# A change to a kernel

A Trainium2 kernel in Tile. Each change is traced through the code before it is run; then its result is given, and at the end why.

## The inputs

From the reference program:

~~~python
D_MODEL = 1024
BATCH = 1
SEQ = 1024
DEPTH = 1
DEC_BATCH = 8
DEC_SEQ = 16
PAST_LEN = 512
CHUNK = 64
MIX_WIDTH = D_MODEL
DN_WIDTH = MIX_WIDTH // 2
DN_HEADS = 4
DN_HEAD_DIM = DN_WIDTH // DN_HEADS
CONV_WIDTH = 4
CONV_CH = 3 * DN_WIDTH
POOL_WIDTH = MIX_WIDTH - DN_WIDTH
POOL_WINDOWS = (2, 4, 8, 16)
POOL_GROUPS = len(POOL_WINDOWS)
POOL_GROUP_DIM = POOL_WIDTH // POOL_GROUPS
POOL_HIST = max(POOL_WINDOWS) - 1
D_FF = 2816
N_IN = 4 * DN_WIDTH + 2 * DN_HEADS + POOL_WIDTH
EPS = 1e-6
kernel_name = "hybrid_deltanet_pool_macaron_step"
_drawn_inputs = setup_inputs
def setup_inputs(seed: int = 0) -> dict:
    key = jax.random.key(seed)
    ks = jax.random.split(key, 24)
    f32 = jnp.float32
    nrm = lambda k, shape, s: jax.random.normal(k, shape, f32) * s
    dt = jnp.exp(jax.random.uniform(ks[10], (DEPTH, DN_HEADS), f32, np.log(1e-3), np.log(1e-1)))
    return {
        "x_prompt": nrm(ks[0], (BATCH, SEQ, D_MODEL), 1.0),
        "x_sample": nrm(ks[1], (DEC_BATCH, DEC_SEQ, D_MODEL), 1.0),
        "state_delta": nrm(ks[2], (DEPTH, DEC_BATCH, DN_HEADS, DN_HEAD_DIM, DN_HEAD_DIM), 0.05),
        "state_conv": nrm(ks[3], (DEPTH, DEC_BATCH, CONV_WIDTH - 1, CONV_CH), 1.0),
        "state_pool": nrm(ks[4], (DEPTH, DEC_BATCH, POOL_HIST, POOL_WIDTH), 1.0),
        "norm_ffn1": 1.0 + nrm(ks[5], (DEPTH, D_MODEL), 0.02),
        "w_ffn1_gate": nrm(ks[6], (DEPTH, D_MODEL, D_FF), D_MODEL ** -0.5),
        "w_ffn1_up": nrm(ks[7], (DEPTH, D_MODEL, D_FF), D_MODEL ** -0.5),
        "w_ffn1_down": nrm(ks[8], (DEPTH, D_FF, D_MODEL), D_FF ** -0.5),
        "norm_mix": 1.0 + nrm(ks[9], (DEPTH, D_MODEL), 0.02),
        "w_in": nrm(ks[11], (DEPTH, D_MODEL, N_IN), D_MODEL ** -0.5),
        "conv_w": nrm(ks[12], (DEPTH, CONV_WIDTH, CONV_CH), CONV_WIDTH ** -0.5),
        "a_log": jnp.log(jax.random.uniform(ks[13], (DEPTH, DN_HEADS), f32, 1.0, 16.0)),
        "dt_bias": dt + jnp.log(-jnp.expm1(-dt)),
        "o_norm": 1.0 + nrm(ks[14], (DEPTH, DN_HEAD_DIM), 0.02),
        "w_pool": nrm(ks[15], (DEPTH, POOL_GROUPS, POOL_GROUP_DIM, POOL_GROUP_DIM), POOL_GROUP_DIM ** -0.5),
        "pool_scale": 1.0 + nrm(ks[16], (DEPTH, POOL_WIDTH), 0.02),
        "w_out": nrm(ks[17], (DEPTH, MIX_WIDTH, D_MODEL), MIX_WIDTH ** -0.5),
        "norm_ffn2": 1.0 + nrm(ks[18], (DEPTH, D_MODEL), 0.02),
        "w_ffn2_gate": nrm(ks[19], (DEPTH, D_MODEL, D_FF), D_MODEL ** -0.5),
        "w_ffn2_up": nrm(ks[20], (DEPTH, D_MODEL, D_FF), D_MODEL ** -0.5),
        "w_ffn2_down": nrm(ks[21], (DEPTH, D_FF, D_MODEL), D_FF ** -0.5),
        "norm_final": 1.0 + nrm(ks[22], (D_MODEL,), 0.02),
    }
def setup_inputs(seed=0):
    import zlib
    import numpy as np
    out = dict(_drawn_inputs(seed))
    spreads = {}
    factors = {'norm_ffn1': 4.562,
     'o_norm': 8.0,
     'pool_scale': 5.667,
     'norm_ffn2': 8.0,
     'norm_final': 2.812}
    for name, (base, spread) in spreads.items():
        noise = np.random.default_rng([zlib.crc32(name.encode()), seed]).standard_normal(out[name].shape)
        drawn = base * np.exp(spread * noise) if base else spread * noise
        out[name] = __import__('jax').numpy.asarray(drawn.astype(out[name].dtype))
    for name, factor in factors.items():
        out[name] = (out[name] * factor).astype(out[name].dtype)
    return out
~~~

## The kernel

This version passes the check below. Parts that the changes do not touch are left out, as marked.

~~~python
from contextlib import ExitStack
import concourse.bass as bass
import concourse.tile as tile
from concourse import mybir
from concourse._compat import with_exitstack
F32 = mybir.dt.float32
F32R = mybir.dt.float32r
AF = mybir.ActivationFunctionType
ALU = mybir.AluOpType
AX = mybir.AxisListType
P = 128
PRIO = 0
D = 1024
KT = D // P
DFF = 2816
NF = DFF // P
SEQ = 1024
NB, NS = 8, 16
TOK = SEQ + NB * NS
NH = 4
EPS = 1e-6
CHUNKS = [(0, 512), (512, 320), (832, 320)]
HIST = 15
WINS = (2, 4, 8, 16)
C_ID, C_TRI, C_STRIL, C_TRIS, C_STRILS, C_BLK, C_M16, C_M32, C_M64, C_NBLK, C_LOW, C_LOWS = [i * P for i in range(12)]
C_E16 = 12 * P
C_IND = C_E16 + 16
C_REC = C_IND + 8
C_END = C_REC + 64
@with_exitstack
def trunk(ctx: ExitStack, tc: tile.TileContext, xin, s0, convst, poolst, cm_in, vec_in, small_in,
# ... lines 32 to 34 left out
    V, A, G, T, SY = nc.vector, nc.scalar, nc.gpsimd, nc.tensor, nc.sync
    class Products:
        t = 0.0
        def put(self, r, time):
            self.t += time
        def matmul(self, out, lhs, rhs, **k):
            n = 1
            for d in out.shape[1:]:
                n *= d
            self.put(nc.tensor.matmul(out, lhs, rhs, **k),
                     n / 2400 + .003 if lhs.dtype == F32R else max(n, lhs.shape[-1]) / 600)
        def transpose(self, out, lhs, rhs):
            self.put(nc.tensor.transpose(out, lhs, rhs), out.shape[-1] / 1200)
    T = Products()
    const = ctx.enter_context(tc.tile_pool(name="const", bufs=1, side="left"))
    psum = ctx.enter_context(tc.tile_pool(name="psum", bufs=2, space=bass.MemoryType.PSUM))
    main = ctx.enter_context(tc.tile_pool(name="main", bufs=1, side="left"))
    uid = [0]
    def nm(s):
        uid[0] += 1
        return f"{s}_{uid[0]}"
    def pt(tag, shape=None):
        t = psum.tile([P, 512], F32, tag=tag, name=nm("ps_" + tag))
        return t
    vec = const.tile([P, 32 + 48 + 8 + 1], F32, tag="vec", name="vec")
    SY.dma_start(vec, vec_in)
    ident = const.tile([P, P], F32, tag="ident", name="ident")
    ones = const.tile([P, P], F32, tag="ones", name="ones")
    V.memset(ones, 1.0)
    epst = const.tile([P, 1], F32, tag="epst", name="epst")
# ... lines 65 to 67 left out
    SIZE = {f"A{i}": 2048 for i in range(7)} | {f"B{i}": 2560 for i in range(7)} | {f"R{i}": 1024 for i in range(4)}
    SIZE |= {"Q": 2048} | {f"O{i}": 1024 for i in range(7)}
    SIZE |= {f"x{c}{i}": KT // 2 * n for c, (_, n) in enumerate(CHUNKS) for i in range(2)}
    def region(tag, dt=F32):
        return main.tile([P, SIZE[tag]], dt, tag=tag, name=nm(tag))
    for tag in SIZE:
        region(tag)
    X = [None] * 3
    def x_new(c):
        X[c] = [region(f"x{c}{i}").rearrange("p (k n) -> p k n", k=KT // 2) for i in range(2)]
    def x_dma(c, dram, back=False):
        o, n = CHUNKS[c][0] * KT, KT // 2 * CHUNKS[c][1]
        for i in range(2):
            t, d = X[c][i].rearrange("p k n -> p (k n)"), dram[:, o + i * n:o + (i + 1) * n]
            SY.dma_start(d if back else t, t if back else d)
    def xk(c, k):
        return X[c][k // 4][:, k % 4, :]
    class Slots:
        def __init__(self):
            self.mem, self.n = {}, {}
        def place(self, t, *items):
            o = 0
            for tag, cols, bufs in items:
                for _ in range(bufs):
                    self.mem.setdefault(tag, []).append(t[:, o:o + cols])
                    o += cols
            assert o <= t.shape[-1], (o, items)
        def get(self, tag, *dims, slot=None):
            ring = self.mem[tag]
            if slot is None:
                slot = self.n.get(tag, 0)
                self.n[tag] = slot + 1
            size = 1
            for d in dims:
                size *= d
            t = ring[slot % len(ring)][:, :size]
            if len(dims) == 2:
                t = t.rearrange("p (a b) -> p a b", a=dims[0])
            if len(dims) == 3:
                t = t.rearrange("p (a b c) -> p a b c", a=dims[0], b=dims[1])
            return t
    W = {}
    pending = []
    def pace(ins):
        if pending:
            with tc.issue_after(ins):
                pending.pop(0)()
    def weights(raws, splits):
        W.update(raws=raws, splits=splits, i=0)
    def load_unit(src, e=None):
        i = W["i"]
        W["i"] += 1
        m = src.shape[-1]
        raw = region(W["raws"][i % len(W["raws"])])[:, :m]
        pace(SY.dma_start(raw, src).ins)
        hi, lo = [region(t, F32R)[:, :m] for t in W["splits"][i % len(W["splits"])]]
        A.copy(hi, raw)
        (e or V).tensor_sub(lo, raw, hi.bitcast(F32))
        return [t.rearrange("p (k c) -> p k c", c=P) for t in (hi, lo)]
    def load_mix(src, kind):
        with tc.high_priority(offset=300):
            return load_unit(src, G if kind in "o" else V)
    def mm3(out, whi, wlo, mhi, mlo, start, stop):
        T.matmul(out, whi, mhi, start=start, stop=False)
        T.matmul(out, whi, mlo, start=False, stop=False)
        T.matmul(out, wlo, mhi, start=False, stop=stop)
    def rstd_parts(c, tmp, r, fast=True):
        o, n = CHUNKS[c]
        acc = None
        for k in range(KT):
            s = tmp("nacc" if k == 0 else "nsq")[:, :n]
            A.activation(s, xk(c, k), AF.Square)
            if acc is None:
                acc = s
            else:
                V.tensor_add(acc, acc, s)
        if fast:
            yield
            yield from rstd_rest(n, acc, r)
        else:
            ss = pt("d")[:, :n]
            T.matmul(ss, ones, acc, start=True, stop=True)
            A.activation(r, ss, AF.Sqrt, bias=epst, scale=1.0 / D)
            V.reciprocal(r, r)
    def rstd_rest(n, acc, r):
        at = [min(i, n - P) for i in range(0, n, P)]
# ... lines 154 to 156 left out
        rt = const.tile([P, 4], F32, tag="rt", name=nm("rt"), bufs=3)[:, :len(at)]
# ... lines 158 to 163 left out
        A.copy(r, pr)
    def rstd_of(c, tmp, r, fast):
        for _ in rstd_parts(c, tmp, r, fast):
            pass
        return r
    def scale_split(c, wi, hi, lo):
        for k in range(KT):
            w = vec[:, wi * 8 + k:wi * 8 + k + 1]
            A.mul(hi[k], xk(c, k), w)
            V.scalar_tensor_tensor(lo[k], xk(c, k), w, hi[k].bitcast(F32), ALU.mult, ALU.subtract)
    def h_tiles(c):
        n = CHUNKS[c][1]
        t = [region(f"A{i}", F32R).rearrange("p (k n) -> p k n", n=n) for i in range(4)]
        return [[t[2 * j + k // 4][:, k % 4, :] for k in range(KT)] for j in range(2)]
    PAIRS = ((256, "A", (0, 0)), (320, "B", (1, 2)))
    STEPS = "B11 B21 T2 T1 T3 T4 B22".split()
    def halves(p):
        n, _, cs = PAIRS[p]
        return [[X[c][i][:, :, j * n:(j + 1) * n] if p == 0 else X[c][i] for i in range(2)] for j, c in enumerate(cs)]
    def operands(p, wi, RS):
        n, reg, cs = PAIRS[p]
        ns = Slots()
        op, turn = {}, [0]
        def split(name, src):
            t = region(f"{reg}{STEPS.index(name)}", F32R)[:, :8 * n].rearrange("p (s k n) -> p s k n", s=2, k=4)
            A.copy(t[:, 0], src)
            turn[0] += 1
            e = V if (name in ("B11", "T1") if RS else turn[0] % 2) else G
            e.tensor_sub(t[:, 1], src, t[:, 0].bitcast(F32))
            op[name] = [[t[:, s, k, :] for k in range(4)] for s in range(2)]
        def norm(c):
            m = CHUNKS[c][1]
            r = RS.get(c)
            if r is None:
                if not ns.mem:
                    ns.place(region(f"{reg}6"), ("nacc", 512, 1), ("nsq", 512, 2), ("r", 512, 1))
                r = ns.get("r", m)
                for _ in rstd_parts(c, lambda tag: ns.get(tag, 512), r):
                    yield op
            for k in range(KT):
                V.scalar_tensor_tensor(xk(c, k), xk(c, k), vec[:, wi * 8 + k:wi * 8 + k + 1], r, ALU.mult, ALU.mult)
                if k == 3:
                    yield op
            yield op
        (l1, l2), (r1, r2) = halves(p)
        for c in cs[:1 + p]:
            yield from norm(c)
        split("B11", l1)
        V.tensor_sub(l1, l1, r1)
        yield op
        split("T1", l1)
        yield op
        split("B21", l2)
        V.tensor_sub(r1, r2, r1)
        yield op
        split("B22", r2)
        yield op
        V.scalar_tensor_tensor(r2, l1, -1.0, r2, ALU.mult, ALU.subtract)
        split("T2", r2)
        yield op
        split("T3", r1)
        yield op
        V.scalar_tensor_tensor(l2, r2, -1.0, l2, ALU.mult, ALU.subtract)
        split("T4", l2)
        yield op
    def plain(f, units, cs, H, RS, fs, gk):
        g, u = units
        for c in cs:
            n = CHUNKS[c][1]
            pg, pu = pt("a")[:, :n], pt("b")[:, :n]
            for ps, (whi, wlo) in ((pg, g), (pu, u)):
                for k in range(KT):
                    mm3(ps, whi[:, k, :], wlo[:, k, :], H[c][0][k], H[c][1][k], k == 0, k == KT - 1)
            sg, su, go = fs.get("sg", n), fs.get("su", n), fs.get("go", 2, n)
            V.tensor_mul(sg, pg, RS[c])
            A.activation(sg, sg, AF.Silu)
            V.tensor_mul(su, pu, RS[c])
            V.tensor_mul(sg, sg, su)
            A.copy(go[:, 0], sg)
            G.tensor_sub(go[:, 1], sg, go[:, 0].bitcast(F32))
            SY.dma_start(gk[c][f].rearrange("p (s n) -> p s n", s=2), go.bitcast(F32))
    def gate_up(p, op, fs, wg, wu, gk, beside=lambda f: None):
        n, _, cs = PAIRS[p]
        gs = Slots()
        if p == 0:
            gs.place(region("x00"), ("p1", n, 2), ("c2", n, 2), ("c3", n, 2), ("sum", 512, 1))
            gs.place(region("x01", F32R), ("go", 4 * n, 2))
        else:
            gs.place(region("x10"), ("p1", n, 2), ("c2", n, 2))
            gs.place(region("x11"), ("c3", n, 2), ("sum", 512, 1))
            for i in range(2):
                gs.place(region(f"x2{i}", F32R), ("go", 4 * n, 1))
        for i in range(4):
            gs.place(region(f"R{i}"), ("raw", 1024, 1))
        gs.place(region("Q"), ("raw", 1024, 1), ("s", 512, 2))
        ring = [0]
        def piece(*src, more=None):
            t = region(f"O{ring[0] % 7}", F32R)
            ring[0] += 1
            hi, lo = t[:, :512], t[:, 512:]
            if len(src) == 2:
                t = gs.get("s", 512)
                G.tensor_add(t, *src)
                src = [t]
            src = src[0]
            if more:
                G.tensor_add(more[0], src, more[1])
            A.copy(hi, src)
            V.tensor_sub(lo, src, hi.bitcast(F32))
            return [x.rearrange("p (k c) -> p k c", k=4) for x in (hi, lo)]
        def product(ps, w, name, start=True, stop=True):
            (whi, wlo), (hhi, hlo) = w, op[name]
            for k in range(4):
                T.matmul(ps, whi[:, k, :], hhi[k], start=start and k == 0, stop=False, skip_group_check=True)
                T.matmul(ps, whi[:, k, :], hlo[k], start=False, stop=False, skip_group_check=True)
                T.matmul(ps, wlo[:, k, :], hhi[k], start=False, stop=stop and k == 3, skip_group_check=True)
        def load(f):
            raws = gs.get("raw", 1024), gs.get("raw", 1024)
            SY.dma_start(raws[0], wg[f])
            pace(SY.dma_start(raws[1], wu[f]).ins)
            return [r[:, i * 512:(i + 1) * 512] for r in raws for i in range(2)]
        def early(f):
            g1, g2, u1, u2 = w = load(f)
            be = pt("c")[:, :n]
            sm = gs.get("sum", 512)
            product(be, piece(u1, u2, more=(sm, g1)), "T1")
            c3 = gs.get("c3", n)
            A.mul(c3, be, -1.0)
            return w, c3, sm
        def keep(f, j, go, src):
            A.copy(go[:, 2 * j], src)
            G.tensor_sub(go[:, 2 * j + 1], src, go[:, 2 * j].bitcast(F32))
            d = gk[cs[j]][f].rearrange("p (s n) -> p s n", s=2)
            SY.dma_start(d[:, :, j * n:(j + 1) * n] if p == 0 else d, go[:, 2 * j:2 * j + 2].bitcast(F32))
        def tail(f, u2, al, p1, go):
            product(al, piece(u2), "T4", False, True)
            V.scalar_tensor_tensor(p1, al, -1.0, p1, ALU.mult, ALU.mult)
            keep(f, 0, go, p1)
        last = nxt = None
        for i, f in enumerate(fs):
            al, ga = pt("a")[:, :n], pt("b")[:, :n]
            p1, c2, go = gs.get("p1", n), gs.get("c2", n), gs.get("go", 4, n)
            if i == 0:
                nxt = early(f)
            (g1, g2, u1, u2), c3, sm = nxt
            product(al, piece(g1), "B11", True, True)
            A.copy(p1, al)
            product(ga, piece(g2), "B21")
            V.tensor_add(p1, p1, ga)
            A.activation(p1, p1, AF.Silu)
            if last:
                tail(*last)
            product(al, piece(sm), "T2", False, True)
            V.tensor_sub(c2, al, c3)
            de = pt("d")[:, :n]
            product(de, piece(sm, g2), "B22")
            V.tensor_add(c2, c2, de)
            A.activation(c2, c2, AF.Silu)
            if i + 1 < len(fs):
                nxt = early(fs[i + 1])
            product(al, piece(g1, u1), "T3", False, True)
            V.tensor_sub(c3, c3, al)
            G.tensor_mul(c2, c2, c3)
            keep(f, 1, go, c2)
            last = (f, u2, al, p1, go)
            beside(f)
        tail(*last)
    def down(c, wd, home, beside, done):
        n = CHUNKS[c][1]
        cuts = [(f0, min(8, NF - f0)) for f0 in range(0, NF, 8)]
        beside = iter(beside)
        groups = [(0, 1)] + [(d,) for d in range(2, KT)]
        for ds in groups:
            ps = {d: pt("d")[:, :n] for d in ds}
            for f0, m in cuts:
                for d in ds:
                    whi, wlo = load_unit(wd[d][:, f0 * P:(f0 + m) * P])
                    for i in range(m):
                        f = f0 + i
                        mm3(ps[d], whi[:, i, :], wlo[:, i, :], home[f][:, :n], home[f][:, n:], f == 0, f == NF - 1)
                    next(beside, None)
            for d in ds:
                V.scalar_tensor_tensor(xk(c, d), ps[d], 0.5, xk(c, d), ALU.mult, ALU.add)
                if done:
                    done(d)
        for _ in beside:
            pass
    SPLITS = (("O0", "O1"), ("O2", "O3"), ("O4", "O5"))
    def half_step(wi, wg, wu, gk, early):
        first = wi == 0
        src = xin if first else x_keep
        n, reg, cs = PAIRS[1]
        weights(("R0", "R1", "R2", "R3"), SPLITS)
        fs, ns = Slots(), Slots()
        rows = []
        for i in range(6):
            t = region(f"A{i}", F32R)
            rows += [t[:, j * n:(j + 1) * n] for j in range(6)]
        H = {c: [rows[16 * j + 8 * s:16 * j + 8 * s + 8] for s in range(2)] for j, c in enumerate(cs)}
        fs.place(region("x00"), ("sg", n, 2), ("su", n, 2))
        fs.place(region("x01", F32R), ("go", 2 * n, 2))
        ns.place(region("B6"), ("nacc", 512, 1), ("nsq", 512, 2))
        rq = region("Q")
        RS = {c: rq[:, j * 512:j * 512 + n] for j, c in enumerate(cs)}
        def norm(c):
            rstd_of(c, lambda tag: ns.get(tag, 512), RS[c], True)
        units = []
        for c, w in ((1, wg), (2, wu)):
            if first and c == 1:
                units.append(load_unit(w[0]))
            if first:
                x_new(c)
                x_dma(c, xin)
            scale_split(c, wi, *H[c])
            if not units or c == 2:
                units.append(load_unit(w[0]))
            if first and c == 1:
                SY.dma_start(ident, cm_in[:, :P])
            norm(c)
            if not first:
                x_dma(c, x_keep, True)
        for f in range(early):
            plain(f, units if f == 0 else (load_unit(wg[f]), load_unit(wu[f])), cs, H, RS, fs, gk)
        op = None
        for op in operands(1, wi, RS):
            pass
        nxt = [None, None]
        def beside(f):
            if f == early:
                x_new(0)
                x_dma(0, src)
            if f == early + 1:
                nxt[0] = operands(0, wi, {})
            if f > early:
                nxt[1] = next(nxt[0], nxt[1])
        gate_up(1, op, range(early, NF), wg, wu, gk, beside)
        for op in nxt[0]:
            nxt[1] = op
        fetch(1, gk, "B0", "B1", "B2", "B3", "B4", "B5")
        gate_up(0, nxt[1], range(NF), wg, wu, gk)
        rest()
    def downs(wd, gk, src, done=lambda c: None, after=lambda c: ()):
        weights(("R0", "R1", "O6"), SPLITS)
        x_new(1)
        fetch_x(1, src)
        fetch(0, gk, "B6", "x20", "x21", *[f"A{i}" for i in range(7)])
        x_new(0)
        fetch_x(0, src)
        down(1, wd, homes[1], (), done(1))
        rest()
        fetch(0, gk, "B0", "B1")
        rest()
        x_new(2)
        fetch(2, gk, "B2", "B3", "B4", "B5")
        fetch_x(2, src)
        down(0, wd, homes[0], after(1), done(0))
        rest()
        fetch(2, gk, "B6", "B0")
        rest()
        down(2, wd, homes[2], after(0), done(2))
        for _ in after(2):
            pass
        homes.clear()
    homes = {}
    def fetch(c, gk, *where):
        homes.setdefault(c, [])
        out = homes[c]
        n = 2 * CHUNKS[c][1]
        for tag in where:
            t = region(tag, F32R)
            for i in range(min(SIZE[tag] // n, NF - len(out))):
                f = len(out)
                out.append(t[:, i * n:(i + 1) * n])
                pending.append(lambda f=f: SY.dma_start(out[f].bitcast(F32), gk[c][f]))
    def fetch_x(c, dram):
        o, n = CHUNKS[c][0] * KT, KT // 2 * CHUNKS[c][1]
        for i in range(2):
            pending.append(lambda i=i: SY.dma_start(X[c][i].rearrange("p k n -> p (k n)"), dram[:, o + i * n:o + (i + 1) * n]))
    def rest():
        while pending:
            pending.pop(0)()
    half_step(0, wg1, wu1, g_keep, 4)
    downs(wd1, g_keep, xin)
    weights(("R0", "R1", "O6"), SPLITS)
    ms = Slots()
    mt = ms.get
    WIDE = HIST + 512 + NB * (HIST + NS)
    cm = region("Q")[:, :C_END]
    SY.dma_start(cm, cm_in)
    def cmat(c):
        return cm[:, c:c + P]
# ... lines 455 to 467 left out
    rb = mt("rstd", 640)
# ... lines 469 to 485 left out
    wab = const.tile([P, KT, 16], F32R, tag="wab", name="wab")
    A.copy(wab[:, :, 0:8], wabr)
    V.tensor_sub(wab[:, :, 8:16], wabr, wab[:, :, 0:8].bitcast(F32))
    S = [None] * NH
    free = [mt("S", P) for _ in range(5)]
    def ms_extra(t, n):
        return {tag: t[:, i * n:(i + 1) * n] for i, tag in enumerate(("k", "q", "gate"))}
    R = [mt("big", 512), rb[:, :320], rb[:, 320:]]
    ROWS = ((0, 1, 2, 0), (1, 0, 2, 1))
    def mix_block(blk, hb, extra, zrow):
# ... lines 496 to 498 left out
        H = [hb[c] for c in chunks]
        RS = R[0] if blk == 0 else rb
# ... lines 501 to 522 left out
            def col(i, w=4):
                return sc[:, i, :nu * 4].rearrange("p (u h) -> p u h", h=4)
            def bc(t):
                return t.unsqueeze(1).to_broadcast([P, nu, NH])
# ... lines 527 to 559 left out
        def project(w, evac):
            whi, wlo = w
            for i, ((o, n), (hi, lo)) in enumerate(zip(offs, H)):
                ps = pt("a")[:, :n]
                for k in range(KT):
                    mm3(ps, whi[:, k, :], wlo[:, k, :], hi[k], lo[k], k == 0, k == KT - 1)
                    if k % 4 == 4 - 1 and k < KT - 1:
                        yield 0
                with tc.high_priority(offset=PRIO):
                    evac(i, o, n, ps)
                yield 0
        def history(raw, hst, i, o, n, ps):
            m = min(o + n, 512) - o
            V.tensor_mul(raw[:, hst + o:hst + o + m], ps[:, :m], RS[:, o:o + m])
            if m < n:
                sv = raw[:, hst + 512:hst + 512 + NB * (hst + NS)].rearrange("p (b t) -> p b t", b=NB)
                V.tensor_mul(sv[:, :, hst:], ps[:, m:].rearrange("p (b t) -> p b t", b=NB),
                     RS[:, 512:640].rearrange("p (b t) -> p b t", b=NB))
# ... lines 578 to 602 left out
        def out_part(h, *parts):
            for j in range(2):
                w = load_mix(wout[2 * h + j], 'o')
                for (o, n), c in zip(offs, chunks):
                    for d in range(4):
                        po = pt("d")[:, :n]
                        for i, (hi, lo) in enumerate(parts):
                            mm3(po, w[0][:, 4 * i + d, :], w[1][:, 4 * i + d, :], hi[:, o:o + n], lo[:, o:o + n], i == 0, i == 1)
                        x = xk(c, 4 * j + d)
                        with tc.high_priority(offset=0):
                            V.tensor_add(x, x, po)
                        yield 0
        def oz_split(src, hi=None, lo=None, e=None):
            if hi is None:
                hi, lo = mt("ozh", 640), mt("ozl", 640)
            A.copy(hi[:, :nt], src)
            (e or V).tensor_sub(lo[:, :nt], src, hi[:, :nt].bitcast(F32))
            return hi, lo
        def p3(n):
            return pt("b")[:, :n * P].rearrange("p (u c) -> p u c", c=P)
        def get(tag, n, *dims):
            return mt(tag, 4, *dims)[:, :n] if n > 1 else mt(tag + "s", 1, *dims)
        def prework(h, q, k, v, samp):
# ... lines 626 to 644 left out
            DT = get("DT", n, P)
# ... lines 646 to 688 left out
        def inverse(pw):
# ... lines 690 to 704 left out
            def xrow(u, m):
                o = 16 * m if m < 8 else 128 + 8 * (m - 8) - 8
                return Xs[:, u, o + m + 1:o + 16]
# ... lines 708 to 717 left out
            U = pw["U"]
# ... lines 719 to 777 left out
            def finish():
                po = pt("c")[:, :P]
                T.transpose(po, osb, ident)
                gv = gate[:, pw["c0"] + u * P:pw["c0"] + (u + 1) * P]
                V.scalar_tensor_tensor(gv, gv, vec[:, 88:89], po, ALU.mult, ALU.mult)
# ... lines 783 to 866 left out
        def row_of(tag, h):
            row = 0 if tag == "v" else ROWS[blk][h]
            return extra[tag] if row == 2 else mt(tag, 640, slot=row)
        def proj(h):
            k = yield from conv_proj(1, h)
            q = yield from conv_proj(0, h)
            return k, q
        def gate_proj(h):
            gate = row_of("gate", h)
            wgt = load_mix(win[12 + h], 'g')
            yield from project(wgt, lambda i, o, n, ps: V.tensor_mul(gate[:, o:o + n], ps, RS[:, o:o + n]))
            A.activation(gate[:, :nt], gate[:, :nt], AF.Silu)
            return gate
# ... lines 880 to 915 left out
        def mapped(g, z, wpl):
            for o, n in offs:
                ps = pt("d")[:, :n]
                T.matmul(ps, wpl, z[:, o:o + n], start=True, stop=True)
                A.mul(z[:, o:o + n], ps, vec[:, 80 + g:81 + g])
# ... lines 921 to 969 left out
    def pair(acc, *sq):
        turn = [0]
        def get(tag):
            if tag == "nacc":
                return acc
            turn[0] += 1
            return sq[turn[0] % 2]
        return get
# ... lines 978 to 980 left out
    ahead = region("B4")
    z2 = ahead[:, 1536:]
    ahead = ms_extra(ahead, 512)
    blocks = {"A": mix_block(0, hb, ahead, lambda g: z2 if g % 2 == 0 else mt("z", WIDE))}
    def second():
        rows = []
        for tag in ("A0", "A1", "A2", "A3", "B4"):
            t = region(tag, F32R)
            rows += [t[:, i * 320:(i + 1) * 320] for i in range(SIZE[tag] // 320)]
        hb = {c: [rows[16 * (c - 1) + 8 * s:16 * (c - 1) + 8 * s + 8] for s in range(2)] for c in (1, 2)}
        for c in (1, 2):
            scale_split(c, 1, *hb[c])
        blocks["B"] = mix_block(1, hb, kept, lambda g: mt("z", WIDE))
        yield 1.5
    kept = {}
    def spill():
        x_dma(0, x_keep, True)
        kept.update(ms_extra(region("x00"), 640))
        xs = region("x01")
        ms.place(xs, ("S8", 1024, 1), ("kds", P, 2), ("vss", P, 2), ("ATs", P, 2), ("Us", P, 2))
        yield 0
    def task(name):
        b, w = name[0], name[1]
        if w == "H":
            return second()
        if w == "X":
            return spill()
        return blocks[b](w, int(name[2]))
    names = [b + w + str(h) for b in "AB" for w in "pvgmowycnx" for h in range(NH)] + ["Ad0", "Bd0", "Ar0", "BH0", "BX0"]
    names += ["B" + w + str(h) for w in "tzs" for h in range(NH)]
    after = {n: set() for n in names}
    def rule(n, *before):
        after[n].update(before)
    def prev(n, k=1):
        i = int(n[2]) - k
        return n[:2] + str(i) if i >= 0 else "A" + n[1] + str(i + NH) if n[0] == "B" and "A" + n[1] + "0" in after else None
# ... lines 1017 to 1053 left out
    assert not [n for n in fill if n not in names] and len(set(fill)) == len(fill)
    T.t = 0.0
    done, live = {}, {}
    cur = None
    left = list(urgent)
# ... lines 1059 to 1062 left out
        if cur is None and fill and all(i in done for i in after[fill[0]]):
# ... lines 1064 to 1093 left out
    half_step(2, wg2, wu2, g_keep, 4)
# ... lines 1095 to 1097 left out
    def square(c):
        def add(d):
            n = CHUNKS[c][1]
            t = nt.get("nsq" if d else "nacc", n)
            A.activation(t, xk(c, d), AF.Square)
            if d:
                V.tensor_add(squares[c], squares[c], t)
            else:
                squares[c] = t
        return add
# ... lines 1108 to 1141 left out
_OUTS = [("y", (P, KT * TOK)), ("pdelta", (NH, P, P)), ("pconv", (P, 36)), ("ppool", (P, 60)),
         ("sdelta", (NH, P, NB * P)), ("sconv", (P, 12 * NB * 3)), ("spool", (4, P, NB * HIST))]
def kernel(**inputs):
# ... lines 1145 to 1150 left out
    xin = np.concatenate([xT[:, :, o:o + n].transpose(1, 0, 2).reshape(P, KT * n) for o, n in CHUNKS], axis=1)
    def downs(w):
        return w.reshape(NF, P, KT, P).transpose(2, 1, 0, 3).reshape(KT, P, NF * P)
    def cols(w):
        return w.reshape(KT, P, -1, P).transpose(2, 1, 0, 3).reshape(-1, P, KT * P)
# ... lines 1156 to 1180 left out
    args = [nc.dram_tensor(k, v.shape, mybir.dt.from_np(v.dtype), kind="ExternalInput").ap() for k, v in arrays.items()]
    args += [nc.dram_tensor("out_" + k, s, F32, kind="ExternalOutput").ap() for k, s in _OUTS]
    args.append(nc.dram_tensor("x_keep", (P, KT * TOK), F32, kind="Internal").ap())
    args += [nc.dram_tensor(f"g_keep{c}", (NF, P, 2 * n), F32, kind="Internal").ap() for c, (_, n) in enumerate(CHUNKS)]
# ... lines 1185 to 1202 left out
~~~

## The check

Each version is built for the chip and then run in the instruction-level simulator with its race detector on. The run must end, and the outputs must be finite and agree with the reference within bounds. A version can fail by a data race, a semaphore race, a deadlock, NaN or inf, wrong values, a read of memory that it has not written, or a refusal by the build. The simulator fills memory that was never written with NaN and refuses most reads of bytes that still belong to an earlier tile. Tile gives a tile its slot at its first write; tiles of one tag take their slots in the order in which the code first writes them, while other ready work may be reordered; a deadlock over slots is found when the kernel is built.

## Change 1, to the kernel above

~~~diff
--- before.py
+++ after.py
@@ -108,25 +108,35 @@
             return t
     W = {}
     pending = []
-    def pace(ins):
-        if pending:
-            with tc.issue_after(ins):
+    def pace(ins, most=1):
+        with tc.issue_after(ins):
+            for _ in range(min(most, len(pending))):
                 pending.pop(0)()
     def weights(raws, splits):
         W.update(raws=raws, splits=splits, i=0)
-    def load_unit(src, e=None):
+    def load_unit(src, rows=None, e=None):
         i = W["i"]
         W["i"] += 1
-        m = src.shape[-1]
+        m = len(rows) * P if rows else src.shape[-1]
         raw = region(W["raws"][i % len(W["raws"])])[:, :m]
-        pace(SY.dma_start(raw, src).ins)
+        if rows:
+            o = 0
+            while o < len(rows):
+                n = 1
+                while o + n < len(rows) and rows[o + n] == rows[o] + n:
+                    n += 1
+                ins = SY.dma_start(raw[:, o * P:(o + n) * P], src[:, rows[o] * P:(rows[o] + n) * P]).ins
+                o += n
+        else:
+            ins = SY.dma_start(raw, src).ins
+        pace(ins)
         hi, lo = [region(t, F32R)[:, :m] for t in W["splits"][i % len(W["splits"])]]
         A.copy(hi, raw)
         (e or V).tensor_sub(lo, raw, hi.bitcast(F32))
         return [t.rearrange("p (k c) -> p k c", c=P) for t in (hi, lo)]
     def load_mix(src, kind):
         with tc.high_priority(offset=300):
-            return load_unit(src, G if kind in "o" else V)
+            return load_unit(src, None, G if kind in "o" else V)
     def mm3(out, whi, wlo, mhi, mlo, start, stop):
         T.matmul(out, whi, mhi, start=start, stop=False)
         T.matmul(out, whi, mlo, start=False, stop=False)
@@ -175,39 +185,28 @@
         n = CHUNKS[c][1]
         t = [region(f"A{i}", F32R).rearrange("p (k n) -> p k n", n=n) for i in range(4)]
         return [[t[2 * j + k // 4][:, k % 4, :] for k in range(KT)] for j in range(2)]
-    PAIRS = ((256, "A", (0, 0)), (320, "B", (1, 2)))
     STEPS = "B11 B21 T2 T1 T3 T4 B22".split()
-    def halves(p):
-        n, _, cs = PAIRS[p]
-        return [[X[c][i][:, :, j * n:(j + 1) * n] if p == 0 else X[c][i] for i in range(2)] for j, c in enumerate(cs)]
-    def operands(p, wi, RS):
-        n, reg, cs = PAIRS[p]
+    N = CHUNKS[1][1]
+    N0 = CHUNKS[0][1]
+    def operands(wi):
         ns = Slots()
+        ns.place(region("B6"), ("nacc", 512, 1), ("nsq", 512, 2), ("r", 512, 1))
         op, turn = {}, [0]
         def split(name, src):
-            t = region(f"{reg}{STEPS.index(name)}", F32R)[:, :8 * n].rearrange("p (s k n) -> p s k n", s=2, k=4)
+            t = region(f"B{STEPS.index(name)}", F32R)[:, :8 * N].rearrange("p (s k n) -> p s k n", s=2, k=4)
             A.copy(t[:, 0], src)
             turn[0] += 1
-            e = V if (name in ("B11", "T1") if RS else turn[0] % 2) else G
-            e.tensor_sub(t[:, 1], src, t[:, 0].bitcast(F32))
+            (V if turn[0] % 2 else G).tensor_sub(t[:, 1], src, t[:, 0].bitcast(F32))
             op[name] = [[t[:, s, k, :] for k in range(4)] for s in range(2)]
-        def norm(c):
-            m = CHUNKS[c][1]
-            r = RS.get(c)
-            if r is None:
-                if not ns.mem:
-                    ns.place(region(f"{reg}6"), ("nacc", 512, 1), ("nsq", 512, 2), ("r", 512, 1))
-                r = ns.get("r", m)
-                for _ in rstd_parts(c, lambda tag: ns.get(tag, 512), r):
-                    yield op
+        (l1, l2), (r1, r2) = X[1], X[2]
+        for c in (1, 2):
+            r = ns.get("r", N)
+            for _ in rstd_parts(c, lambda tag: ns.get(tag, 512), r):
+                yield op
             for k in range(KT):
                 V.scalar_tensor_tensor(xk(c, k), xk(c, k), vec[:, wi * 8 + k:wi * 8 + k + 1], r, ALU.mult, ALU.mult)
-                if k == 3:
+                if k % 4 == 3:
                     yield op
-            yield op
-        (l1, l2), (r1, r2) = halves(p)
-        for c in cs[:1 + p]:
-            yield from norm(c)
         split("B11", l1)
         V.tensor_sub(l1, l1, r1)
         yield op
@@ -226,37 +225,8 @@
         V.scalar_tensor_tensor(l2, r2, -1.0, l2, ALU.mult, ALU.subtract)
         split("T4", l2)
         yield op
-    def plain(f, units, cs, H, RS, fs, gk):
-        g, u = units
-        for c in cs:
-            n = CHUNKS[c][1]
-            pg, pu = pt("a")[:, :n], pt("b")[:, :n]
-            for ps, (whi, wlo) in ((pg, g), (pu, u)):
-                for k in range(KT):
-                    mm3(ps, whi[:, k, :], wlo[:, k, :], H[c][0][k], H[c][1][k], k == 0, k == KT - 1)
-            sg, su, go = fs.get("sg", n), fs.get("su", n), fs.get("go", 2, n)
-            V.tensor_mul(sg, pg, RS[c])
-            A.activation(sg, sg, AF.Silu)
-            V.tensor_mul(su, pu, RS[c])
-            V.tensor_mul(sg, sg, su)
-            A.copy(go[:, 0], sg)
-            G.tensor_sub(go[:, 1], sg, go[:, 0].bitcast(F32))
-            SY.dma_start(gk[c][f].rearrange("p (s n) -> p s n", s=2), go.bitcast(F32))
-    def gate_up(p, op, fs, wg, wu, gk, beside=lambda f: None):
-        n, _, cs = PAIRS[p]
-        gs = Slots()
-        if p == 0:
-            gs.place(region("x00"), ("p1", n, 2), ("c2", n, 2), ("c3", n, 2), ("sum", 512, 1))
-            gs.place(region("x01", F32R), ("go", 4 * n, 2))
-        else:
-            gs.place(region("x10"), ("p1", n, 2), ("c2", n, 2))
-            gs.place(region("x11"), ("c3", n, 2), ("sum", 512, 1))
-            for i in range(2):
-                gs.place(region(f"x2{i}", F32R), ("go", 4 * n, 1))
-        for i in range(4):
-            gs.place(region(f"R{i}"), ("raw", 1024, 1))
-        gs.place(region("Q"), ("raw", 1024, 1), ("s", 512, 2))
-        ring = [0]
+    def gate_up(wi, wg, wu, gk, H, RB, cs, ahead):
+        gs, ring = Slots(), [0]
         def piece(*src, more=None):
             t = region(f"O{ring[0] % 7}", F32R)
             ring[0] += 1
@@ -271,76 +241,137 @@
             A.copy(hi, src)
             V.tensor_sub(lo, src, hi.bitcast(F32))
             return [x.rearrange("p (k c) -> p k c", k=4) for x in (hi, lo)]
-        def product(ps, w, name, start=True, stop=True):
-            (whi, wlo), (hhi, hlo) = w, op[name]
+        def product(ps, w, hs, start=True, stop=True):
             for k in range(4):
+                (whi, wlo), (hhi, hlo) = w, hs
                 T.matmul(ps, whi[:, k, :], hhi[k], start=start and k == 0, stop=False, skip_group_check=True)
                 T.matmul(ps, whi[:, k, :], hlo[k], start=False, stop=False, skip_group_check=True)
                 T.matmul(ps, wlo[:, k, :], hhi[k], start=False, stop=stop and k == 3, skip_group_check=True)
-        def load(f):
+        def load(f, most=1):
             raws = gs.get("raw", 1024), gs.get("raw", 1024)
             SY.dma_start(raws[0], wg[f])
-            pace(SY.dma_start(raws[1], wu[f]).ins)
+            pace(SY.dma_start(raws[1], wu[f]).ins, most)
             return [r[:, i * 512:(i + 1) * 512] for r in raws for i in range(2)]
-        def early(f):
-            g1, g2, u1, u2 = w = load(f)
-            be = pt("c")[:, :n]
-            sm = gs.get("sum", 512)
-            product(be, piece(u1, u2, more=(sm, g1)), "T1")
-            c3 = gs.get("c3", n)
+        def keep(f, c, go, src):
+            A.copy(go[:, 0], src)
+            G.tensor_sub(go[:, 1], src, go[:, 0].bitcast(F32))
+            SY.dma_start(gk[c][f].rearrange("p (s n) -> p s n", s=2), go.bitcast(F32))
+        H0 = [[H[s][4 * i:4 * i + 4] for s in range(2)] for i in range(2)]
+        def gated0(f, pg, pu):
+            sg, su, go = cs.get("sg", N0), cs.get("su", N0), cs.get("go", 2, N0)
+            V.tensor_mul(sg, pg, RB)
+            A.activation(sg, sg, AF.Silu)
+            yield
+            V.tensor_mul(su, pu, RB)
+            V.tensor_mul(sg, sg, su)
+            keep(f, 0, go, sg)
+            yield
+        def temps():
+            gs.place(region("x10"), ("p1", N, 2), ("c2", N, 2))
+            gs.place(region("x11"), ("c3", N, 2), ("sum", 512, 1))
+            for i in range(2):
+                gs.place(region(f"x2{i}", F32R), ("go1", 2 * N, 1), ("go2", 2 * N, 1))
+        def fifth(w):
+            be, sm, c3 = pt("c")[:, :N], gs.get("sum", 512), gs.get("c3", N)
+            product(be, piece(w[2], w[3], more=(sm, w[0])), op["T1"])
             A.mul(c3, be, -1.0)
-            return w, c3, sm
-        def keep(f, j, go, src):
-            A.copy(go[:, 2 * j], src)
-            G.tensor_sub(go[:, 2 * j + 1], src, go[:, 2 * j].bitcast(F32))
-            d = gk[cs[j]][f].rearrange("p (s n) -> p s n", s=2)
-            SY.dma_start(d[:, :, j * n:(j + 1) * n] if p == 0 else d, go[:, 2 * j:2 * j + 2].bitcast(F32))
-        def tail(f, u2, al, p1, go):
-            product(al, piece(u2), "T4", False, True)
-            V.scalar_tensor_tensor(p1, al, -1.0, p1, ALU.mult, ALU.mult)
-            keep(f, 0, go, p1)
-        last = nxt = None
-        for i, f in enumerate(fs):
-            al, ga = pt("a")[:, :n], pt("b")[:, :n]
-            p1, c2, go = gs.get("p1", n), gs.get("c2", n), gs.get("go", 4, n)
-            if i == 0:
-                nxt = early(f)
-            (g1, g2, u1, u2), c3, sm = nxt
-            product(al, piece(g1), "B11", True, True)
+            return c3, sm
+        def left_gate(al, g1, g2):
+            p1, ga = gs.get("p1", N), pt("b")[:, :N]
+            w1 = piece(g1)
+            product(al, w1, op["B11"])
             A.copy(p1, al)
-            product(ga, piece(g2), "B21")
+            w2 = piece(g2)
+            product(ga, w2, op["B21"])
             V.tensor_add(p1, p1, ga)
             A.activation(p1, p1, AF.Silu)
-            if last:
-                tail(*last)
-            product(al, piece(sm), "T2", False, True)
+            return p1, w1, w2
+        def right_gate(al, sm, g2, c3):
+            c2, de = gs.get("c2", N), pt("d")[:, :N]
+            product(al, piece(sm), op["T2"], False)
             V.tensor_sub(c2, al, c3)
-            de = pt("d")[:, :n]
-            product(de, piece(sm, g2), "B22")
+            product(de, piece(sm, g2), op["B22"])
             V.tensor_add(c2, c2, de)
             A.activation(c2, c2, AF.Silu)
-            if i + 1 < len(fs):
-                nxt = early(fs[i + 1])
-            product(al, piece(g1, u1), "T3", False, True)
+            return c2
+        def right_up(f, al, g1, u1, c2, c3):
+            product(al, piece(g1, u1), op["T3"], False)
             V.tensor_sub(c3, c3, al)
-            G.tensor_mul(c2, c2, c3)
-            keep(f, 1, go, c2)
-            last = (f, u2, al, p1, go)
-            beside(f)
-        tail(*last)
+            V.tensor_mul(c2, c2, c3)
+            keep(f, 2, gs.get("go2", 2, N), c2)
+        def left_up(f, al, w4, p1):
+            product(al, w4, op["T4"], False)
+            V.scalar_tensor_tensor(p1, al, -1.0, p1, ALU.mult, ALU.mult)
+            keep(f, 1, gs.get("go1", 2, N), p1)
+        gs.place(region("Q"), ("raw", 1024, 1), ("s", 512, 2))
+        for i in range(4):
+            gs.place(region(f"R{i}"), ("raw", 1024, 1))
+        build = operands(wi)
+        op = None
+        for f in range(ahead):
+            g1, g2, u1, u2 = load(f)
+            pg, pu = pt("b")[:, :N0], pt("a")[:, :N0]
+            done = gated0(f, pg, pu)
+            product(pg, piece(g1), H0[0], True, False)
+            product(pg, piece(g2), H0[1], False, True)
+            next(done)
+            product(pu, piece(u1), H0[0], True, False)
+            product(pu, piece(u2), H0[1], False, True)
+            next(done)
+            for _ in range(3):
+                op = next(build, op)
+        for op in build:
+            pass
+        temps()
+        for f in range(ahead, NF):
+            g1, g2, u1, u2 = w = load(f)
+            c3, sm = fifth(w)
+            al = pt("a")[:, :N]
+            p1, w1, w2 = left_gate(al, g1, g2)
+            pg, pu = pt("b")[:, :N0], pt("c")[:, :N0]
+            done = gated0(f, pg, pu)
+            product(pg, w1, H0[0], True, False)
+            product(pg, w2, H0[1], False, True)
+            next(done)
+            c2 = right_gate(al, sm, g2, c3)
+            product(pu, piece(u1), H0[0], True, False)
+            right_up(f, al, g1, u1, c2, c3)
+            w4 = piece(u2)
+            product(pu, w4, H0[1], False, True)
+            next(done)
+            left_up(f, al, w4, p1)
+        yield
+        last = None
+        nxt = None
+        for f in range(ahead):
+            if not nxt:
+                w = load(f, 3)
+                nxt = w, fifth(w)
+            (g1, g2, u1, u2), (c3, sm) = nxt
+            al = pt("a")[:, :N]
+            p1, _, _ = left_gate(al, g1, g2)
+            if last:
+                left_up(last[0], last[1], piece(last[2]), last[3])
+            c2 = right_gate(al, sm, g2, c3)
+            if f + 1 < ahead:
+                w = load(f + 1, 3)
+                nxt = w, fifth(w)
+            right_up(f, al, g1, u1, c2, c3)
+            last = f, al, u2, p1
+        left_up(last[0], last[1], piece(last[2]), last[3])
     def down(c, wd, home, beside, done):
         n = CHUNKS[c][1]
-        cuts = [(f0, min(8, NF - f0)) for f0 in range(0, NF, 8)]
+        fs = list(home)
+        cuts = [(i, fs[i:i + 8]) for i in range(0, NF, 8)]
         beside = iter(beside)
         groups = [(0, 1)] + [(d,) for d in range(2, KT)]
         for ds in groups:
             ps = {d: pt("d")[:, :n] for d in ds}
-            for f0, m in cuts:
+            for at, cut in cuts:
                 for d in ds:
-                    whi, wlo = load_unit(wd[d][:, f0 * P:(f0 + m) * P])
-                    for i in range(m):
-                        f = f0 + i
-                        mm3(ps[d], whi[:, i, :], wlo[:, i, :], home[f][:, :n], home[f][:, n:], f == 0, f == NF - 1)
+                    whi, wlo = load_unit(wd[d], cut)
+                    for i, f in enumerate(cut):
+                        mm3(ps[d], whi[:, i, :], wlo[:, i, :], home[f][:, :n], home[f][:, n:], at + i == 0, at + i == NF - 1)
                     next(beside, None)
             for d in ds:
                 V.scalar_tensor_tensor(xk(c, d), ps[d], 0.5, xk(c, d), ALU.mult, ALU.add)
@@ -349,92 +380,73 @@
         for _ in beside:
             pass
     SPLITS = (("O0", "O1"), ("O2", "O3"), ("O4", "O5"))
-    def half_step(wi, wg, wu, gk, early):
+    AHEAD = 6
+    def half_step(wi, wg, wu, gk):
         first = wi == 0
         src = xin if first else x_keep
-        n, reg, cs = PAIRS[1]
-        weights(("R0", "R1", "R2", "R3"), SPLITS)
-        fs, ns = Slots(), Slots()
-        rows = []
-        for i in range(6):
-            t = region(f"A{i}", F32R)
-            rows += [t[:, j * n:(j + 1) * n] for j in range(6)]
-        H = {c: [rows[16 * j + 8 * s:16 * j + 8 * s + 8] for s in range(2)] for j, c in enumerate(cs)}
-        fs.place(region("x00"), ("sg", n, 2), ("su", n, 2))
-        fs.place(region("x01", F32R), ("go", 2 * n, 2))
-        ns.place(region("B6"), ("nacc", 512, 1), ("nsq", 512, 2))
-        rq = region("Q")
-        RS = {c: rq[:, j * 512:j * 512 + n] for j, c in enumerate(cs)}
-        def norm(c):
-            rstd_of(c, lambda tag: ns.get(tag, 512), RS[c], True)
-        units = []
-        for c, w in ((1, wg), (2, wu)):
-            if first and c == 1:
-                units.append(load_unit(w[0]))
-            if first:
+        x_new(0)
+        for i in range(2):
+            for j in range(2):
+                o = i * 4 * N0 + j * 2 * N0
+                SY.dma_start(X[0][i][:, 2 * j:2 * j + 2, :].rearrange("p k n -> p (k n)"), src[:, o:o + 2 * N0])
+        if first:
+            for c in (1, 2):
                 x_new(c)
-                x_dma(c, xin)
-            scale_split(c, wi, *H[c])
-            if not units or c == 2:
-                units.append(load_unit(w[0]))
-            if first and c == 1:
-                SY.dma_start(ident, cm_in[:, :P])
-            norm(c)
-            if not first:
+                pending.append(lambda c=c: x_dma(c, xin))
+        else:
+            for c in (1, 2):
                 x_dma(c, x_keep, True)
-        for f in range(early):
-            plain(f, units if f == 0 else (load_unit(wg[f]), load_unit(wu[f])), cs, H, RS, fs, gk)
-        op = None
-        for op in operands(1, wi, RS):
+        H = h_tiles(0)
+        cs = Slots()
+        cs.place(region("A4"), ("sg", N0, 2), ("su", N0, 1), ("rb", N0, 1))
+        cs.place(region("A5", F32R), ("go", 2 * N0, 2))
+        ns = Slots()
+        ns.place(region("A6"), ("nacc", 512, 1), ("nsq", 512, 2))
+        RB = cs.get("rb", N0)
+        if first:
+            SY.dma_start(ident, cm_in[:, :P])
+        scale_split(0, wi, *H)
+        rstd_of(0, lambda tag: ns.get(tag, 512), RB, True)
+        run = gate_up(wi, wg, wu, gk, H, RB, cs, AHEAD)
+        next(run)
+        homes.clear()
+        rows = list(range(AHEAD, NF)) + list(range(AHEAD))
+        fetch(1, gk, rows[:18], *[f"A{i}" for i in range(6)])
+        for _ in run:
             pass
-        nxt = [None, None]
-        def beside(f):
-            if f == early:
-                x_new(0)
-                x_dma(0, src)
-            if f == early + 1:
-                nxt[0] = operands(0, wi, {})
-            if f > early:
-                nxt[1] = next(nxt[0], nxt[1])
-        gate_up(1, op, range(early, NF), wg, wu, gk, beside)
-        for op in nxt[0]:
-            nxt[1] = op
-        fetch(1, gk, "B0", "B1", "B2", "B3", "B4", "B5")
-        gate_up(0, nxt[1], range(NF), wg, wu, gk)
+        fetch(1, gk, rows[18:], "A6", "B0")
         rest()
     def downs(wd, gk, src, done=lambda c: None, after=lambda c: ()):
         weights(("R0", "R1", "O6"), SPLITS)
         x_new(1)
         fetch_x(1, src)
-        fetch(0, gk, "B6", "x20", "x21", *[f"A{i}" for i in range(7)])
-        x_new(0)
-        fetch_x(0, src)
+        rows = list(range(NF))
+        fetch(0, gk, rows[:14], *[f"B{i}" for i in range(1, 7)], "x20", "x21")
         down(1, wd, homes[1], (), done(1))
         rest()
-        fetch(0, gk, "B0", "B1")
-        rest()
-        x_new(2)
-        fetch(2, gk, "B2", "B3", "B4", "B5")
-        fetch_x(2, src)
+        fetch(0, gk, rows[14:], "A0", "A1", "A2", "A3")
+        fetch(2, gk, rows[:4], "B0")
         down(0, wd, homes[0], after(1), done(0))
         rest()
-        fetch(2, gk, "B6", "B0")
+        fetch(2, gk, rows[4:], "B1", "B2", "B3", "B4", "B5")
+        x_new(2)
+        fetch_x(2, src)
         rest()
         down(2, wd, homes[2], after(0), done(2))
         for _ in after(2):
             pass
-        homes.clear()
     homes = {}
-    def fetch(c, gk, *where):
-        homes.setdefault(c, [])
-        out = homes[c]
+    def fetch(c, gk, rows, *where):
+        out = homes.setdefault(c, {})
         n = 2 * CHUNKS[c][1]
+        left = list(rows)
         for tag in where:
             t = region(tag, F32R)
-            for i in range(min(SIZE[tag] // n, NF - len(out))):
-                f = len(out)
-                out.append(t[:, i * n:(i + 1) * n])
+            for i in range(min(SIZE[tag] // n, len(left))):
+                f = left.pop(0)
+                out[f] = t[:, i * n:(i + 1) * n]
                 pending.append(lambda f=f: SY.dma_start(out[f].bitcast(F32), gk[c][f]))
+        assert not left
     def fetch_x(c, dram):
         o, n = CHUNKS[c][0] * KT, KT // 2 * CHUNKS[c][1]
         for i in range(2):
@@ -442,7 +454,7 @@
     def rest():
         while pending:
             pending.pop(0)()
-    half_step(0, wg1, wu1, g_keep, 4)
+    half_step(0, wg1, wu1, g_keep)
     downs(wd1, g_keep, xin)
     weights(("R0", "R1", "O6"), SPLITS)
     ms = Slots()
@@ -1091,7 +1103,7 @@
     SY.dma_start(pconv, cout.rearrange("p t j -> p (t j)"))
     SY.dma_start(sconv, scout.rearrange("p t b j -> p (t b j)"))
     SY.dma_start(ppool, ucar.rearrange("p g t -> p (g t)"))
-    half_step(2, wg2, wu2, g_keep, 4)
+    half_step(2, wg2, wu2, g_keep)
     nt = Slots()
     nt.place(region("Q"), ("nacc", 512, 1), ("nsq", 512, 1), ("r", 512, 2))
     squares = {}
~~~

### Trace

**Step 1. Hunks in order.**
- `pace`: pops up to `most` entries of `pending`, default 1, always under `tc.issue_after`.
- `load_unit`: new `rows` argument; raw tile [128, len(rows)*128], one DMA per contiguous run, then one `pace(ins)`. `load_mix` passes `None` for `rows`.
- `operands`: serves chunks 1 and 2 only, in B0..B6, with norm scratch in B6.
- `plain` is gone. `gate_up` becomes a generator: chunk 0 plain (H in A0..A3, scratch A4/A5), chunks 1/2 by the seven products; PSUM tags a..d; raws in Q and R0..R3; pieces in O0..O6.
- `down`: follows the key order of a dict `home`.
- `half_step`: AHEAD = 6; X[0] stays resident; fetches of chunk 1 into A0..A6 and B0.
- `downs`: new placement of chunk 0 and chunk 2 fetches; some `rest()` and `x_new(0)` lines removed.
- `fetch`: takes `rows`, fills a dict, asserts that no row is left.

**Step 2. Is X[1] or X[2] read before its load is issued?** In the first half step, `pending` holds `x_dma(1)` and `x_dma(2)`. `load(0)` pops the first before the first `next(build, op)`, and `load(1)` pops the second. Three `next` calls run per trip. Chunk 1 has one yield after its squares and two in its scaling loop, before any from `rstd_rest` (left out). Chunk 2's squares therefore start at the fourth call or later, in trip f=1, after `load(1)`. The order holds. In the second half step both are resident, and `x_dma(c, x_keep, True)` precedes the in-place scaling.

**Step 3. Space and reuse in the gate phase.** A4: sg 2*512 + su 512 + rb 512 = 2048, exactly its size. A5: go 2*1024 = 2048. x10: 2*320 + 2*320 = 1280 of 1280. x11: 640 + 512 = 1152. x20: 640 + 640 = 1280. B6 scratch: 2048 of 2560, and `split("B22")` takes a new B6 tile only after both norms have read `r`. `temps()` comes after `for op in build`, so X[1] and X[2] have had their last reads. These all fit.

**Step 4. Do held pieces survive the ring of seven O tiles?** A middle trip makes eight pieces: T1's, w1, w2, sm, sm+g2, u1, g1+u1 and u2. w1 and w2 end with `product(pg, w2, H0[1], False, True)`, before the fourth. w4 ends in `left_up` of the same trip. No tile is needed beyond its turn.

**Step 5. PSUM.** Two slots each for a, b, c and d make eight banks. In the middle loop ga and pg take b, be and pu take c, al takes a, and de takes d. In the last loop al(f) ends in `left_up` during trip f+1, before al(f+2) is first written. Does interleaving pu's group with al's clear bits? The PSUM page of the Trainium skill says that a group's first matmul clears written-bits over its own bank only; pu and al sit in different banks. T2, T3 and T4 keep adding to al in the former order.

**Step 6. Lookahead raws.** Five raw slots, two per load. Trip f+1 calls `left_up(last[0], ...)`, the last reader of u2(f), before `load(f+2)`. The single `sum` slot is last read in `right_gate(f)`, before `fifth(w)` for f+1. c3 and p1 have two slots each. Order is kept.

**Step 7. Chunk 1 fetch.** `rows` is 6..21, 0..5. `rows[:18]` fills A0..A5 three at a time (2048 // 640). Six loads popping three each issue all 18. Rows 0 and 1 are the last of these, popped by `load(5, 3)` in trip f=4. Their stores come from `left_up` in trips 1 and 2, so the data is already in DRAM order. The remaining four go to A6 (three) and B0 (one), then `rest()`. Chunk 1 is fully issued before `down(1, ...)`.

**Step 8. `down(1)` in `downs`.** Pending holds two `fetch_x(1)` entries and 14 rows of chunk 0: two each in B1..B6, one each in x20 and x21. `down` makes 2*3 + 6*3 = 24 `load_unit` calls, one pop each, which exceeds 16. X[1] is loaded by the second call, before the first `V.scalar_tensor_tensor(xk(c, d), ...)`. Cuts are [6..13], [14..21], [0..5]; start falls on position 0 and stop on position 21. Sound.

**Step 9. `down(0)`: are rows 14..21 issued before their matmuls?** After `rest()` come `fetch(0, gk, rows[14:], "A0", "A1", "A2", "A3")` and `fetch(2, gk, rows[:4], "B0")`, and then `down(0, ...)` at once. The removed text had a `rest()` between its last chunk 0 fetch and `down(0, ...)`; none stands there now. Pending is rows 14..21 of chunk 0, then four of chunk 2. Layout: 14 and 15 in A0, 16 and 17 in A1, 18 and 19 in A2, 20 and 21 in A3.

The first group is (0, 1):
- cut [0..7]: calls 1 and 2 pop rows 14 and 15.
- cut [8..15]: calls 3 and 4 pop 16 and 17. Rows 14 and 15 are already issued.
- cut [16..21], d=0: call 5 pops row 18, and then `mm3(ps[d], ..., home[f][:, :n], home[f][:, n:], ...)` reads 16, 17, 18, 19, 20 and 21.

Rows 19, 20 and 21 have no write in the program yet. Call 6 (d=1) pops 19, and rows 20 and 21 wait for calls 7 and 8, in group (2,).

**Step 10. Does anything else issue them?** `beside` is `after(1)`, which is empty in the first `downs`. `pace` is called in `load_unit` with `most=1`. The run-splitting loop issues one DMA per contiguous cut and still paces once. Nothing closes it. With no earlier writer, no dependency makes the matmuls wait for those fetches; the later DMA is ordered after the read instead. The second half of A2 is unwritten in its new tile, and A3's new tile has not been written at all: those bytes belong to the chunk 1 home.

**Step 11. Remaining places.** Chunk 2's remaining 18 rows go into B1..B5, up to four per region, and `rest()` precedes `down(2)`. `x_new(2)` follows the last use of x20 and x21 as chunk 0 homes. X[0] is never overwritten by the gate phase, so dropping its reload is sound.

**Step 12. Forecast.** One fault stands, and it is met on every schedule: the first `down(0)` reads rows 19..21 of chunk 0 before their fetch. The expected report is a read of unwritten bytes, or of bytes still owned by the earlier tile. The builder might instead stop on A3, a tile read before it has a slot, as a refusal or a deadlock; this is less likely. Wrong values would need the read to be let through.

Verdict before the run: it reads memory that it has not written, or goes out of bounds (chance of passing: 4 in 100).

### Result

The version read memory that it had not written, or went out of bounds.

~~~text
RuntimeError: Attempt to read data for sbuf tensor A2_498_5290 (id: 329) accessed memory that's potentially conflicting with
  - A2_334_3760 (line 72, id: 197)
~~~

## Trying a fix

Step 9 found this: row 19 of chunk 0 sits in the second half of A2, so the read of `A2_498_5290` meets bytes of the earlier `A2_334_3760`. A repair must issue rows 14..21 before `down(0, ...)`; a `rest()` directly after their `fetch` does so, leaving chunk 2's rows paced.

~~~diff
--- before.py
+++ after.py
@@ -426,4 +426,5 @@
         rest()
         fetch(0, gk, rows[14:], "A0", "A1", "A2", "A3")
+        rest()
         fetch(2, gk, rows[:4], "B0")
         down(0, wd, homes[0], after(1), done(0))
~~~

All eight late rows of chunk 0 now precede their matmuls, and `down(1, ...)`, the last reader of A0..A3, stands earlier, so no slot cycle arises. The four B0 rows of chunk 2 still fit the 24 weight loads. Both calls of `downs` get the repair. What remains is a fault hidden behind the first one, chiefly in the second half step or in the left-out code of the final norm. Chance of passing: 85 in 100.

The patched version passed the check.

The run confirms that issuing rows 14..21 before `down(0, ...)` clears the failure; no run tested other changed hunks alone, and the patched version was not run on a chip. The patch cures the fault. It gives up pacing these eight rows beside weight loads, while chunk 2's four B0 rows stay paced. A `rest()` just before `down(0, ...)` would also cover the reads, but would drain those four too. The statement that a repair must issue all of rows 14..21 before `down(0, ...)` is stricter than the rule, and not all eight rows were late: paced one per call, rows 14..18 were issued before their first reads, and only rows 19..21 were late. By the count of pops, it would be enough to have issued those three before the third cut's first matmuls; no run tried that.

## Why change 1 failed

The deciding rule is in the code: `fetch` only appends closures to `pending`, a queued fetch writes nothing until it is popped, and a read traced before its write cannot wait for it. Before the change, the `rest()` after `fetch(0, gk, "B0", "B1")` emptied the queue ahead of `down(0, ...)`. A chip would be harmed too (not run): the matmuls would take whatever bytes lay there, giving wrong sums.

The trace in hindsight. The forecast was right by the real cause. Step 9 decided it, by counting the pops of `load_unit` against the rows that the third cut reads; steps 8 and 10 hold as well. Step 2 leaned on `rstd_rest`, left out in part, but more yields there only delay chunk 2. Step 12's doubt about A3 is settled only so far: the read of A2 failed first, and the build did not refuse. The patched version issues rows 20 and 21 before their reads, so A3 is covered as well.

To carry over. When a change moves queued loads or drops a drain such as `rest()`, count the pops call by call against the first read of each row, since a queued fetch writes nothing until it is popped.
